# A change to a kernel

A Trainium2 kernel in raw Bass. Each change is traced through the code before it is run; then its result is given, and at the end why.

## The inputs

From the reference program:

~~~python
D_MODEL = 1024
BATCH = 1
SEQ = 256
DEPTH = 1
MEM_LEN = 256
DA_HEADS = 4
DA_HEAD_DIM = 64
DA_V_DIM = 2 * DA_HEAD_DIM
DA_QK_WIDTH = DA_HEADS * 2 * DA_HEAD_DIM
DA_WIDTH = DA_HEADS * DA_V_DIM
RW_HEADS = 4
RW_HEAD_DIM = 64
RW_WIDTH = RW_HEADS * RW_HEAD_DIM
RW_DECAY_LORA = 64
RW_AAA_LORA = 64
RW_GATE_LORA = 128
RW_COLS = 3 * RW_WIDTH + RW_DECAY_LORA + RW_AAA_LORA + RW_GATE_LORA
MEM_HEADS = 4
MEM_HEAD_DIM = 64
MEM_WIDTH = MEM_HEADS * MEM_HEAD_DIM
D_MIX = DA_WIDTH + RW_WIDTH + MEM_WIDTH
D_IN = 2 * DA_QK_WIDTH + DA_WIDTH + RW_COLS + MEM_WIDTH
Q_BLOCK = 128
N_GROUPS = 4
EXPERTS_PER_GROUP = 4
N_EXPERTS = N_GROUPS * EXPERTS_PER_GROUP
TOP_K_IN_GROUP = 2
D_EXPERT = 512
RMS_EPS = 1e-6
RW_GN_EPS = 64e-5
MASK_VALUE = -1e30
DEPTH_2 = 2
HEAD_DIM = 64
N_HEADS = D_MODEL // HEAD_DIM
A_HEADS = N_HEADS // 2
A_BRANCHES = ((128, 1), (512, 4), (2048, 16))
B_HEADS = N_HEADS - A_HEADS
B_Q_RANK = D_MODEL // 4
IDX_HEADS = 8
IDX_DIM = 32
TOPK_MAX = 256
def setup_inputs(seed=0):
    out = dict(first_inputs(seed))
    for name, value in second_inputs(seed + 1).items():
        if name != "x":
            out[name + "_2"] = value
    return out
def setup_inputs(seed=0):
    import zlib
    import numpy as np
    out = dict(_drawn_inputs(seed))
    spreads = {}
    factors = {'da_lambda_q2': 2.722,
     'da_lambda_k2': 22.514,
     'rw_w2': 22.561,
     'rw_k_k': 23.313,
     'rw_k_a': 3.92,
     'rw_gn_w': 18.435,
     'rw_gn_b': 29.231,
     'mem_norm': 7.357,
     'mem_q_norm': 7.652,
     'mem_k_norm': 8.0,
     'b_group_router': 15.965,
     'b_expert_router': 30.75,
     'final_g_2': 23.823,
     'hyb_cq_g_2': 49.007,
     'swa_sinks_2': 11.321,
     'da_q_norm': 8.0,
     'da_k_norm': 5.717,
     'da_lambda_q1': 46.376,
     'da_lambda_k1': 64.0,
     'da_subln': 6.274,
     'ffn_norm': 6.031,
     'norm_g_2': 2.695,
     'rel_bias_table_2': 3.867}
    for name, (base, spread) in spreads.items():
        noise = np.random.default_rng([zlib.crc32(name.encode()), seed]).standard_normal(out[name].shape)
        drawn = base * np.exp(spread * noise) if base else spread * noise
        out[name] = jnp.asarray(drawn.astype(out[name].dtype))
    for name, factor in factors.items():
        out[name] = (out[name] * factor).astype(out[name].dtype)
    return out
~~~

## The kernel

This version passes the check below. Parts that the changes do not touch are left out, as marked.

~~~python
from contextlib import ExitStack
import numpy as np
import concourse.bass as bass
from concourse import mybir
F32 = mybir.dt.float32
F32R = mybir.dt.float32r
I32 = mybir.dt.int32
ALU = mybir.AluOpType
ACT = mybir.ActivationFunctionType
AX = mybir.AxisListType
P = 128
S = 256
T = S // P
D = 1024
KD = D // P
HD = 64
SLOT_TILES = 3
SLOT = KD * SLOT_TILES * P
GU = 2 * KD * P
PIECES = {"a": (0, GU // 2), "b": (GU // 2, GU), "d": (GU, SLOT)}
PIECE_STEPS = {lo // (SLOT_TILES * P): part_ for part_, (lo, _) in PIECES.items()}
BIG = 1e30
GONE = -3e38
D_FF, D_EXPERT, N_EXPERTS = 2816, 512, 16
FF_TILES = D_FF // P
EXPERT_TILES = D_EXPERT // P
MOE_TILES = N_EXPERTS * EXPERT_TILES
GROUPS = 4
GROUP_TILES = MOE_TILES // GROUPS
N_RW, N_QKV, N_MEM, N_OUT, N_HYB, N_SWA = 3, 5, 2, 3, 8, 4
RW_TILES = (6, 7, 2, 3, 0, 1, 4, 5)
RW0 = 0
QKV0 = RW0 + N_RW
# ... lines 34 to 44 left out
N_SLOTS = FFD0 + FF_TILES
PCOL = {}
# ... lines 47 to 50 left out
PCOLS = sum(n for _, n in PCOL.values())
PROW = {}
for _name, _n in (("gn_w", 256), ("gn_b", 256), ("b_router", 20), ("sinks", 16), ("final_g", 1024)):
    PROW[_name] = sum(n for _, n in PROW.values()), _n
PROWS = sum(n for _, n in PROW.values())
SMALLW = {}
for _name, _n in (("w2a2", 256), ("g2", 256), ("router", 160), ("wq", 1536)):
    SMALLW[_name] = sum(n for _, n in SMALLW.values()), _n
SMALLWS = sum(n for _, n in SMALLW.values())
LEVELS = (1, 2, 4, 8, 16, 32, 64)
CONSTS = {}
# ... lines 62 to 65 left out
CONSTW = sum(n for _, n in CONSTS.values())
DA_SLOPES = [2.0 ** (-8.0 * (h + 1) / 4) for h in range(4)]
KAPPA = float(np.exp(-0.5))
LAM_INIT = 0.8 - 0.6
RMS_EPS = 1e-6
TOP_ROUNDS = S // 4 // 8
RW_GN_EPS = 64e-5
def block_program(nc, wstream, x_in, mem_in, pos_in, pos_cols_in, pcol_in, prow_in, smallw_in, const_in, table_in, bias_lookup_in,
                  bias_dram, out):
    ctx = ExitStack()
    with ctx:
        def sb(name, shape, dt=F32):
            return ctx.enter_context(nc.sbuf_tensor(name, shape, dt))
        sems = {}
        def S_(name):
            if name not in sems:
                sems[name] = ctx.enter_context(nc.semaphore(name))
            return sems[name]
        raw = sb("raw", [P, 2, SLOT])
        w_hi = sb("w_hi", [P, 2, SLOT], F32R)
        w_lo = sb("w_lo", [P, 2, SLOT], F32R)
# ... lines 87 to 100 left out
        ps = ctx.enter_context(nc.psum_tensor("ps", [P, 8, 512], F32))
        def at(kb, *shape):
            n = int(np.prod(shape))
            o = int(kb * 256)
            assert o + n <= arena_kb * 256
            v = arena[:, o:o + n]
            names = "abcd"[:len(shape)]
            if len(shape) > 1:
                v = v.rearrange(f"p ({' '.join(names)}) -> p {' '.join(names)}", **dict(zip(names[1:], shape[1:])))
            return v
        def part(table, of, name):
            o, n = table[name]
            return of[:, o:o + n]
        def pc(name):
            return part(PCOL, pcol, name)
        def pr(name):
            return part(PROW, prow, name)
        def cst(name):
            return part(CONSTS, const, name)
        def sw(name):
            return part(SMALLW, smallw, name)
        ident = cst("ident")
        taken = [0]
        def stats(n):
            o = taken[0]
            taken[0] += n
            assert taken[0] <= 256
            return stat[:, o:o + n]
# ... lines 129 to 131 left out
        minus_half = stats(2)
# ... lines 133 to 160 left out
        two = {name: at(8 + 2 * i if i < 8 else 16 + 2 * i, 2, S) for i, name in enumerate(
            ("sig", "cum", "cumx", "a", "kk0", "sq", "kkn", "kp", "b", "tmp", "e0", "e1", "e2"))}
        rw_ar = at(60, 2, T, 2, P)
        rw_b, rw_k, rw_rk = at(64, 2, S), at(66, 2, S), at(68, 2, S)
# ... lines 165 to 195 left out
        def rts(*shape):
            n = int(np.prod(shape))
            o = rt_taken[0]
            rt_taken[0] += n
            v = at(4, 1024)[:, o:o + n]
            return v if len(shape) == 1 else v.rearrange("p (a b) -> p a b", b=shape[1])
# ... lines 202 to 221 left out
        def n_dest(view, c):
            return lambda t, w: view[:, t, c:c + w]
# ... lines 224 to 244 left out
            n_first = [j for j, it in enumerate(tiles) if it[0] != "T"]
# ... lines 246 to 263 left out
        def side_job(n, t):
            return T * (n - QKV0) + t
# ... lines 266 to 286 left out
        DA_UNITS = 8
        QUAD = 4
        def pv_place(u):
            return ps[:, 6 + u // QUAD % 2, P * (u % QUAD):P * (u % QUAD) + P]
        def by_token(v, t):
            return v.rearrange("p (j t e) -> p j t e", t=T, e=P)[:, :, t, :]
        def g_of(i):
            return pc("norm_g")[:, 8 * i:8 * i + 8]
# ... lines 295 to 306 left out
        def turned(c, k):
            bank = 6 + k // 2 % 2 if c == 1 else 4 + k // 2
            return ps[:, bank, S * (k % 2):S * (k % 2) + S]
        ffs = [(MOE0, MOE_TILES, 0), (FFA0, FF_TILES, MOE_TILES), (FFB0, FF_TILES, MOE_TILES + FF_TILES),
               (FFC0, FF_TILES, MOE_TILES + 2 * FF_TILES), (FFD0, FF_TILES, MOE_TILES + 3 * FF_TILES)]
        def plus(value, i, per):
            return value if i is None else i * per + value
        def ff_loop(eng, tile, tiles, unroll=None):
            unroll = unroll or (EXPERT_TILES if tiles == MOE_TILES else 2)
            tile(0)
            tile(1)
            with eng.Fori(0, (tiles - 4) // unroll) as i:
                for j in range(unroll):
                    tile(2 + j, i, unroll)
            tile(tiles - 2)
            tile(tiles - 1)
        def group_tiles(eng, tile, flush):
            for g in range(GROUPS):
                ff_loop(eng, lambda f, i=None, per=0: tile(g, f, i, per), GROUP_TILES, EXPERT_TILES)
                if g % 2:
                    flush(g)
        block = ctx.enter_context(nc.Block())
        @block.sync
        def _(sp):
            def load(part_, slot, n, i=None):
                lo, hi = PIECES[part_]
                src = wstream[n, :, lo:hi] if i is None else wstream[bass.ds(2 * i + n, 1), :, lo:hi].rearrange(
                    "o p n -> (o p) n")
                if n >= 2:
                    sp.wait_ge(S_(f"hi_{part_}"), plus(n - 1, i, 2))
                    sp.wait_ge(S_(f"lo_{part_}"), plus(n - 1, i, 2))
                sp.dma_start(raw[:, slot, lo:hi], src).then_inc(S_(f"raw_{part_}{slot}"), 16)
            for t in range(T):
                sp.dma_start(x_res[:, t, :], x_in[P * t:P * t + P, :]).then_inc(S_(f"x_loaded{t}"), 16)
            for n in range(2):
                for part_ in PIECES:
                    load(part_, n, n)
            load("a", 0, 2)
            load("b", 0, 2)
# ... lines 346 to 355 left out
            sp.wait_ge(S_("out_written"), 16 * T)
        @block.gpsimd
        def _(pool):
            def inverse_rms(i):
                pool.wait_ge(S_("ssq_ready"), i + 1)
                if i:
                    pool.wait_ge(S_("xs_ready"), i)
                    pool.wait_ge(S_("xs1_ready"), i)
                nc.gpsimd.tensor_scalar(meansq, ssq, RMS_EPS, None, ALU.add).then_inc(S_("meansq_ready"), 1)
                pool.wait_ge(S_("meansq_ready"), i + 1)
                nc.gpsimd.tensor_tensor(rstd, meansq, minus_half, ALU.pow).then_inc(S_("rstd_ready"), 1)
            pool.dma_start(tab[0:34, :], table_in).then_inc(S_("tab_loaded"), 16)
            pool.dma_start(oh[0:34], bias_lookup_in).then_inc(S_("tab_loaded"), 16)
            nc.gpsimd.memset(minus_half, -0.5).then_inc(S_("pool_const"), 1)
            pool.wait_ge(S_("pool_const"), 1)
            inverse_rms(0)
            pool.wait_ge(S_("raw_d0"), 16)
            pool.dma_start(const[:, P:CONSTW], const_in[:, P:CONSTW]).then_inc(S_("const_loaded"), 16)
            at_wq, at_gain = SMALLW["wq"][0], PROW["final_g"][0]
            pool.dma_start(smallw[:, 0:at_wq], smallw_in[:, 0:at_wq]).then_inc(S_("smallw_loaded"), 16)
            pool.dma_start(prow[:, 0:at_gain], prow_in[0:at_gain].partition_broadcast(P)).then_inc(S_("prow_loaded"), 16)
            pool.dma_start(posi[:, 0:S], pos_in[0:1, :].rearrange("a s -> (a s)").partition_broadcast(P)
                           ).then_inc(S_("pos_loaded"), 16)
            pool.dma_start(posi[:, S:S + T], pos_cols_in).then_inc(S_("pos_loaded"), 16)
            pool.wait_ge(S_("l1t_ready"), 2)
            pool.wait_ge(S_("elem_done"), 1)
            for i, lvl in enumerate(LEVELS[1:]):
                if i >= 2:
                    pool.wait_ge(S_("inv_prod"), 2 * i - 2)
                m = cst("level_t")[:, P * (i + 1):P * (i + 2)].unsqueeze(1).broadcast_to([P, 8, P])
                nc.gpsimd.tensor_tensor(levt[i % 2], l1t, m, ALU.mult).then_inc(S_("lev_ready"), 1)
            pool.wait_ge(S_("inv_mm"), 2 * (len(LEVELS) - 1))
            pool.dma_start(mem_sb[:, :, :], mem_in.rearrange("(t p) d -> p t d", p=P)).then_inc(S_("mem_loaded"), 16)
            inverse_rms(1)
            pool.wait_ge(S_("att_scores"), 1)
            for v in range(2):
                row = vec_sb[0:16, v, P - 1:P]
                pool.dma_start(bias_dram[v], bass.AP(row.tensor, row.offset, [list(row.ap[0]), [-1, P], [1, 3 * P]])
                               ).then_inc(S_("vec_stored"), 16)
            pool.wait_ge(S_("att_out"), ATT1[1] // QUAD)
            pool.dma_start(smallw[:, at_wq:SMALLWS], smallw_in[:, at_wq:SMALLWS]).then_inc(S_("smallw_loaded"), 16)
            pool.dma_start(prow[:, at_gain:PROWS], prow_in[at_gain:PROWS].partition_broadcast(P)).then_inc(
                S_("prow_loaded"), 16)
            for i in (2, 3):
                inverse_rms(i)
            pool.wait_ge(S_("vec_stored"), 32)
            pool.wait_ge(S_("y_added"), 2)
            pool.dma_start(zb, bias_dram[0].rearrange("h p c -> p h c")).then_inc(S_("bias_loaded"), 16)
            inverse_rms(4)
            pool.wait_ge(S_("bias_loaded"), 16)
            pool.wait_ge(S_("key_mask"), T)
            for u in range(*ATT3):
                un = units[u]
                w = un["nk"] * P
                if u - ATT3[0] >= 2:
                    pool.wait_ge(S_("att_max"), u - 1)
                nc.gpsimd.tensor_tensor(bz[:, u % 2, :, 0:w], un["z"],
                                        smask[:, un["t"], 0:w].unsqueeze(1).broadcast_to([P, 2, w]), ALU.add
                                        ).then_inc(S_("att_bz"), 1)
            pool.wait_ge(S_("att_out"), ATT3[1] // QUAD)
# ... lines 416 to 420 left out
        def _(act):
            step = [0]
            def link(ins):
                step[0] += 1
                ins.then_inc(S_("act_step"), 1)
                act.wait_ge(S_("act_step"), step[0])
            def split_hi(n, part_, i=None, per=0):
                slot = n % 2
                lo, hi = PIECES[part_]
                if n >= 2:
                    act.wait_ge(S_(f"{part_}_used"), plus(n - 1, i, per))
                act.wait_ge(S_(f"raw_{part_}{slot}"), plus(16 * (n // 2 + 1), i, 8 * per))
                nc.scalar.activation(w_hi[:, slot, lo:hi], raw[:, slot, lo:hi], ACT.Copy).then_inc(
                    S_(f"hi_{part_}"), 1)
            def proj(n, evacuate=True):
                if n + 1 < N_SLOTS and n >= OUT0:
                    for part_ in PIECES:
                        split_hi(n + 1, part_)
                if not evacuate:
                    return
                act.wait_ge(S_("d_used"), n + 1)
                pair, n_first, places = psum_places(n)
                last = None
                groups = []
                for j, it, views in places:
                    if it[0] == "T":
                        groups.append((it[1], views[0]))
                    elif it[0] == "W":
                        groups += [(it[1][:, t, :], views[t][:, 0:8]) for t in range(T)]
                    else:
                        groups += [(it[1][:, t, it[2]:it[2] + P], views[t]) for t in range(T)]
                for dst, src in groups:
                    last = nc.scalar.activation(dst, src, ACT.Copy)
                last.then_inc(S_("evacuated"), 1)
            def split_all(n):
                for part_ in PIECES:
                    split_hi(n, part_)
            def side_out(n, t):
                act.wait_ge(*((S_("d_used"), n + 1) if t else (S_("side_psum"), n - QKV0 + 1)))
                tiles = side[n]
                for view in {id(v): v for v, _ in tiles}.values():
                    cols = [c for v, c in tiles if v is view]
                    j = [v is view for v, _ in tiles].index(True)
                    w = P * len(cols)
                    ins = nc.scalar.activation(view[:, t, cols[0]:cols[0] + w], ps[:, 6 + t, P * j:P * j + w], ACT.Copy)
                ins.then_inc(S_("side_out"), 1)
            def norm(c, wait=None):
                norm_squares(c, wait)
                norm_hi(c)
# ... lines 470 to 500 left out
            def exp_unit(u):
                un = units[u]
                w = un["nk"] * P
                act.wait_ge(S_("att_max"), u + 1)
                for m in range(2):
                    ins = nc.scalar.activation(se[:, u % 4, m, 0:w], se[:, u % 4, m, 0:w], ACT.Exp,
                                               bias=nmax[:, u % 4, m:m + 1], accum_out=den[:, u % 8, m:m + 1])
                ins.then_inc(S_("att_exp"), 1)
                if un["kind"] == "c" and u % QUAD == QUAD - 1:
                    at_ = u % 8 - (QUAD - 1)
                    act.wait_ge(S_("sink_max"), (u - ATT4[0]) // QUAD + 1)
                    nc.scalar.activation(esink[:, at_:at_ + QUAD], nsink, ACT.Exp).then_inc(S_("sink_exp"), 1)
            def evac_unit(u):
                un = units[u]
                nb = un["nk"] * (1 if un["kind"] == "da" else 2)
                act.wait_ge(S_("att_tr"), u + 1)
                if u >= 2:
                    act.wait_ge(S_("att_pv"), u - 1)
                nc.scalar.activation(pt[:, u % 2, 0:nb].rearrange("p b t -> p (b t)"), ps[:, 4 + u % 2, 0:nb * P],
                                     ACT.Copy).then_inc(S_("att_pt"), 1)
            def attention(u0, u1):
                for i in range(u0, u1 + 3):
                    if u0 <= i - 2 < u1:
                        evac_unit(i - 2)
                    if i < u1:
                        exp_unit(i)
            def feed_forward(n0, tiles, f0):
                def tile(f, i=None, per=0):
                    n = n0 + f
                    if n + 1 < N_SLOTS:
                        split_hi(n + 1, "a", i, per)
                        split_hi(n + 1, "b", i, per)
                    act.wait_ge(S_("b_used"), plus(n + 1, i, per))
                    if f0 + f >= 2:
                        act.wait_ge(S_("h_ready"), plus(f0 + f - 1, i, per))
                    nc.scalar.activation(silu[:, f % 2, :], ps[:, 4 + f % 2, 0:S], ACT.Silu).then_inc(
                        S_("silu_ready"), 1)
                    if n + 1 < N_SLOTS:
                        split_hi(n + 1, "d", i, per)
                ff_loop(act, tile, tiles)
            def gather(pair):
                for q in range(4):
                    act.wait_ge(S_("pick_psum"), 4 * pair + q + 1)
                    for k in (2 * q, 2 * q + 1):
                        ins = nc.scalar.activation(xT_hi[:, k, :], ps[:, 4 + q, S * (k % 2):S * (k % 2) + S],
                                                   ACT.Copy, scale=norms[3]["gain"][:, k:k + 1])
                    ins.then_inc(S_("pick_hi"), 1)
            def experts_by_group():
                gather(0)
                act.wait_ge(S_("sel_t_psum"), 1)
                nc.scalar.activation(sel_t.rearrange("p g s -> p (g s)"), ps[:, 0:2, :].rearrange("p b s -> p (b s)"),
                                     ACT.Copy)
                nc.scalar.activation(gate_pl, ps[:, 2, 0:16], ACT.Copy).then_inc(S_("places_ready"), 1)
                def h_hi_part(F, i=None, per=0):
                    b = F % 2
                    act.wait_ge(S_("ht_psum"), plus(F + 1, i, per))
                    if F >= 2:
                        act.wait_ge(S_("d_used"), plus(MOE0 + F - 1, i, per))
                    nc.scalar.activation(h_hi[:, b, 0:P], ps[:, 6 + b, 0:P], ACT.Copy).then_inc(S_("ht_hi"), 1)
                def evac(g):
                    act.wait_ge(S_("d_used"), MOE0 + GROUP_TILES * (g + 1))
                    nc.scalar.activation(y_grp[:, g, :], ps[:, 2 * (g % 2):2 * (g % 2) + 2, :].rearrange(
                        "p b s -> p (b s)"), ACT.Copy).then_inc(S_("y_grp_ready"), 1)
                def tile(g, f, i, per):
                    F = GROUP_TILES * g + f
# ... lines 566 to 578 left out
                def flush(g):
                    h_hi_part(GROUP_TILES * (g + 1) - 1)
                    evac(g)
                    if g == 1:
                        gather(1)
# ... lines 584 to 590 left out
            norm(0)
            split_all(RW0 + 1)
            proj(RW0)
            split_all(RW0 + 2)
            act.wait_ge(S_("rw_mixed"), 1)
            nc.scalar.activation(rw_tanh[0:64, :], rw_x[0:64, 6, :], ACT.Tanh)
            nc.scalar.activation(rw_sg, rw_x[:, 7, :], ACT.Sigmoid).then_inc(S_("rw_act_in"), 1)
            act.wait_ge(S_("lam_sum"), 1)
            act.wait_ge(S_("const_loaded"), 16)
            nc.scalar.activation(lame, ps[:, 0, 0:2], ACT.Exp).then_inc(S_("lam_exp"), 1)
            act.wait_ge(S_("vec_psum"), 1)
            nc.scalar.activation(vec_sb[0:16].rearrange("p v j -> p (v j)"),
                                 ps[0:16, 1:3, :].rearrange("p v j -> p (v j)"), ACT.Copy).then_inc(S_("vec_ready"), 1)
            proj(RW0 + 1)
            act.wait_ge(S_("rw_lora"), 1)
            for j in range(2):
                nc.scalar.activation(two["sig"][:, j, :], ps[:, 0, S * j:S * j + S], ACT.Sigmoid, bias=pc("w0")[:, j:j + 1])
            for j in range(2):
                ins = nc.scalar.activation(two["a"][:, j, :], ps[:, 1, S * j:S * j + S], ACT.Sigmoid,
                                           bias=pc("a0")[:, j:j + 1])
            ins.then_inc(S_("rw_sig"), 1)
            split_all(QKV0)
            proj(RW0 + 2)
            act.wait_ge(S_("rw_kksum"), 1)
            nc.scalar.activation(two["sq"].rearrange("p j s -> p (j s)"), ps[:, 3, :], ACT.Sqrt).then_inc(S_("rw_kknorm"), 1)
            nc.scalar.activation(g_tok.rearrange("p t s -> p (t s)"), ps[:, 2, :], ACT.Copy).then_inc(S_("g_ready"), 1)
            act.wait_ge(S_("rw_cum"), 1)
            for j in range(2):
                for c in range(T):
                    w = slice(P * c, P * c + P)
                    q = 2 * j + c
                    nc.scalar.activation(two["e1"][:, j, w], two["cum"][:, j, w], ACT.Exp, scale=-KAPPA,
                                         bias=mid[:, q:q + 1])
                    nc.scalar.activation(two["e2"][:, j, w], two["cum"][:, j, w], ACT.Exp, scale=KAPPA,
                                         bias=nmid[:, q:q + 1])
                    nc.scalar.activation(two["e0"][:, j, w], two["cumx"][:, j, w], ACT.Exp, scale=-KAPPA,
                                         bias=mid[:, q:q + 1])
            nc.scalar.activation(fac, fac, ACT.Exp, scale=-KAPPA).then_inc(S_("rw_exp"), 1)
            side_out(QKV0, 0)
            split_all(QKV0 + 1)
            side_out(QKV0, 1)
            act.wait_ge(S_("rw_tok"), 1)
            nc.scalar.activation(v_tok.rearrange("p t s -> p (t s)"), ps[:, 4, :], ACT.Copy)
            nc.scalar.activation(b_tok, ps[:, 5, 0:S], ACT.Copy)
            nc.scalar.activation(k_tok, ps[:, 5, S:2 * S], ACT.Copy)
            nc.scalar.activation(rk_sum.rearrange("p t h -> p (t h)"), ps[:, 3, 0:8], ACT.Copy).then_inc(S_("tok_ready"), 1)
            for c in range(T):
                act.wait_ge(S_("rw_gram"), c + 1)
                for i in range(2):
                    ins = nc.scalar.activation(
                        l1t[:, 4 * c + i:4 * c + 4:2, :],
                        ps[:, i, :].rearrange("p (j a t) -> p j a t", j=2, a=2)[:, :, 0, :], ACT.Copy)
                ins.then_inc(S_("l1t_ready"), 1)
                if c == 0:
                    split_all(QKV0 + 2)
                side_out(QKV0 + 1, c)
            side_out(QKV0 + 2, 0)
            for i in range(len(LEVELS) - 1):
                for g in range(T):
                    act.wait_ge(S_("inv_prod"), 2 * i + g + 1)
                    if i:
                        act.wait_ge(S_("inv_mm"), 2 * i - 1 + g)
                    nc.scalar.activation(prod[:, 4 * g:4 * g + 4].rearrange("p u t -> p (u t)"), ps[:, g, :], ACT.Copy
                                         ).then_inc(S_("prod_ready"), 1)
                if i < len(PIECES):
# ... lines 656 to 660 left out
            act.wait_ge(S_("rw_var"), 1)
            nc.scalar.activation(rw_st[:, 8:16], rw_st2[:, 0:8], ACT.Sqrt, bias=RW_GN_EPS, scale=1.0 / HD).then_inc(
                S_("rw_gnstd"), 1)
            side_out(QKV0 + 3, 1)
# ... lines 665 to 672 left out
            act.wait_ge(S_("qk_ss"), 1)
            nc.scalar.activation(hss[:, 0:32], hss[:, 0:32], ACT.Sqrt, bias=RMS_EPS, scale=1.0 / HD).then_inc(S_("qk_std"), 1)
            for t in range(T):
                side_out(MEM0 + 1, t)
            act.wait_ge(S_("head_ss"), 1)
            nc.scalar.activation(hss[:, 32:48], hss[:, 32:48], ACT.Sqrt, bias=RMS_EPS, scale=1.0 / HD).then_inc(
                S_("head_std"), 1)
            act.wait_ge(S_("qk_tr"), 1)
# ... lines 681 to 685 left out
            nc.scalar.activation(mqT.rearrange("p j s -> p (j s)"), ps[:, 4, :], ACT.Copy, scale=mqgain)
            nc.scalar.activation(mkT.rearrange("p j s -> p (j s)"), ps[:, 5, :], ACT.Copy, scale=pc("mem_k")).then_inc(
                S_("qk_ready"), 1)
            attention(*ATT1)
            act.wait_ge(S_("head_ss"), 2)
            nc.scalar.activation(hss[:, 0:8], hss[:, 0:8], ACT.Sqrt, bias=RMS_EPS, scale=1.0 / P).then_inc(
                S_("head_std"), 1)
            norm(2)
# ... lines 694 to 703 left out
            with act.Else():
                for b in range(8):
                    act.wait_ge(S_("gate_psum"), b + 1)
                    nc.scalar.activation(gate_b[:, 2 * b:2 * b + 2, :].rearrange("p e s -> p (e s)"), ps[:, b % 2, :],
                                         ACT.Copy).then_inc(S_("gate_ready"), 1)
                feed_forward(*ffs[0])
            act.wait_ge(S_("vec_stored"), 32)
# ... lines 711 to 715 left out
            act.wait_ge(S_("cq_ss"), 1)
            nc.scalar.activation(hss[:, 0:2], hss[:, 0:2], ACT.Sqrt, bias=RMS_EPS, scale=1.0 / S).then_inc(
                S_("head_std"), 1)
            act.wait_ge(S_("cq_tr"), 1)
# ... lines 720 to 723 left out
            nc.scalar.activation(h_qbT.rearrange("p j s -> p (j s)"), ps[:, 5:7, :].rearrange("p b s -> p (b s)"), ACT.Copy)
            nc.scalar.activation(qiT.rearrange("p j s -> p (j s)"), ps[:, 7, :], ACT.Copy).then_inc(S_("qb_ready"), 1)
            for t in range(T):
                act.wait_ge(S_("idx_psum"), t + 1)
# ... lines 728 to 756 left out
        def _(dve):
            step = [0]
            tt, ts, stt = nc.vector.tensor_tensor, nc.vector.tensor_scalar, nc.vector.scalar_tensor_tensor
            def link(ins):
                step[0] += 1
                ins.then_inc(S_("dve_step"), 1)
                dve.wait_ge(S_("dve_step"), step[0])
            def split_lo(n, part_, i=None, per=0):
                slot = n % 2
                lo, hi = PIECES[part_]
                dve.wait_ge(S_(f"hi_{part_}"), plus(n + 1, i, per))
                tt(w_lo[:, slot, lo:hi], raw[:, slot, lo:hi], w_hi[:, slot, lo:hi].bitcast(F32), ALU.subtract
                   ).then_inc(S_(f"lo_{part_}"), 1)
            def split_all(n):
                for part_ in PIECES:
                    split_lo(n, part_)
            def proj(n, residual=False):
                if n + 1 < N_SLOTS:
                    split_all(n + 1)
                if residual:
                    dve.wait_ge(S_("d_used"), n + 1)
                    pair, n_first, places = psum_places(n)
                    w = len(places) * P
                    c = places[0][1][2]
                    for t in range(T):
                        ins = tt(x_res[:, t, c:c + w], ps[:, pair + t, 0:w], x_res[:, t, c:c + w], ALU.add)
                    ins.then_inc(S_("evacuated"), 1)
            def norm(c):
                norm_scale(c)
                norm_lo(c)
            def norm_scale(c):
                n = norms[c]
                if n["norm"]:
                    dve.wait_ge(S_("rstd_ready"), normed[c] + 1)
                    ts((mem_sb if c == 1 else scaled)[:, 0, :], n["src"][:, 0, :], rstd[:, 0:1], None, ALU.mult).then_inc(
                        S_("xs_ready"), 1)
            def norm_lo(c):
                n = norms[c]
                if c == 0:
                    split_lo(0, "a")
                for q in range(4):
                    if c == 0 and q in (1, 3):
                        split_lo(0, "b" if q == 1 else "d")
                    dve.wait_ge(S_("xt_hi"), 4 * c + q + 1)
                    for k in (2 * q, 2 * q + 1):
                        ins = stt(xT_lo[:, k, :], turned(c, k), n["gain"][:, k:k + 1], xT_hi[:, k, :].bitcast(F32),
                                  ALU.mult, ALU.subtract)
                    ins.then_inc(S_("xt_lo"), 1)
            def max_unit(u):
# ... lines 806 to 822 left out
                link(ins)
                nc.vector.tensor_reduce(nmax[:, r], dst, AX.X, ALU.max, negate=True).then_inc(S_("att_max"), 1)
                if un["kind"] == "c" and r == QUAD - 1:
                    dve.wait_ge(S_("att_max"), u + 1)
# ... lines 827 to 832 left out
            def combine_unit(u):
                w, r = units[u]["nk"] * P, u % 4
                dve.wait_ge(S_("att_exp"), u + 1)
                link(nc.vector.reciprocal(rden[:, u % 2], den[:, u % 8]))
                link(tt(nlam1, rden[:, u % 2, 1:2], nlam, ALU.mult))
                link(ts(se[:, r, 0, 0:w], se[:, r, 0, 0:w], rden[:, u % 2, 0:1], None, ALU.mult))
                stt(se[:, r, 0, 0:w], se[:, r, 1, 0:w], nlam1, se[:, r, 0, 0:w], ALU.mult, ALU.add).then_inc(
                    S_("att_comb"), 1)
# ... lines 841 to 864 left out
            def attention(u0, u1, rounds=()):
                for i in range(u0, u1 + 4):
                    if i < u1:
                        max_unit(i)
                    if u0 <= i - 1 < u1 and units[i - 1]["kind"] == "da":
                        combine_unit(i - 1)
                    for r in rounds[2 * (i - u0):2 * (i - u0) + 2] if i < u1 else rounds[2 * (u1 - u0):]:
                        top_round(*r)
                    if i >= u1:
                        rounds = ()
                    if u0 <= i - 4 < u1 and (i - 4) % QUAD == QUAD - 1:
                        out_quad(i - 4)
            def top_round(t, r):
                w = P * (t + 1)
                s_ = sc[:, t, 0:w]
                src = s_ if r == 0 else scw[:, 0:w]
                link(nc.vector.max(m8, src))
                link(nc.vector.match_replace(scw[:, 0:w], m8, src, GONE))
                if r == TOP_ROUNDS - 1:
                    link(tt(smask[:, t, 0:w], scw[:, 0:w], s_, ALU.is_equal))
                    ts(smask[:, t, 0:w], smask[:, t, 0:w], -BIG, None, ALU.mult).then_inc(S_("key_mask"), 1)
            def feed_forward(n0, tiles, f0, index):
                gated = index == 0
                def tile(f, i=None, per=0):
# ... lines 889 to 904 left out
                    dve.wait_ge(S_("h_full"), plus(f0 + f + 1, i, per))
                    tt(h_lo[:, b, :], h32[:, b, :], h_hi[:, b, :].bitcast(F32), ALU.subtract).then_inc(S_("h_ready"), 1)
                    if n + 1 < N_SLOTS:
                        split_lo(n + 1, "d", i, per)
# ... lines 909 to 915 left out
            def gather(pair):
                for q in range(4):
                    dve.wait_ge(S_("pick_hi"), 4 * pair + q + 1)
                    for k in (2 * q, 2 * q + 1):
                        ins = stt(xT_lo[:, k, :], ps[:, 4 + q, S * (k % 2):S * (k % 2) + S],
                                  norms[3]["gain"][:, k:k + 1], xT_hi[:, k, :].bitcast(F32), ALU.mult, ALU.subtract)
                    ins.then_inc(S_("pick_lo"), 1)
            def experts_by_group():
# ... lines 924 to 930 left out
                def h_lo_part(F, i=None, per=0):
                    b = F % 2
                    dve.wait_ge(S_("ht_hi"), plus(F + 1, i, per))
                    tt(h_lo[:, b, 0:P], ps[:, 6 + b, 0:P], h_hi[:, b, 0:P].bitcast(F32), ALU.subtract).then_inc(
                        S_("h_ready"), 1)
                def tile(g, f, i, per):
                    F = GROUP_TILES * g + f
# ... lines 938 to 954 left out
                def flush(g):
                    h_lo_part(GROUP_TILES * (g + 1) - 1)
                    if g == 1:
                        gather(1)
# ... lines 959 to 966 left out
            dve.wait_ge(S_("pcol_loaded"), 16)
            ts(qgain, pc("da_q"), HD ** -0.5, None, ALU.mult)
            ts(mqgain, pc("mem_q"), HD ** -0.5, None, ALU.mult)
            nc.vector.memset(mixgain[:, 4:8], 1.0)
            nc.vector.memset(onegain, 1.0)
            for h in range(4):
                ts(mixgain[:, h:h + 1], pc("subln"), 1.0 - LAM_INIT, None, ALU.mult)
            tt(lamp, pc("lam_q"), pc("lam_k"), ALU.mult).then_inc(S_("setup_done"), 1)
            norm(0)
            split_all(RW0 + 1)
            def shift(*tiles):
                for i, k in enumerate(tiles):
                    tt(rw_d[:, i, 1:S], rw_x[:, k, 0:S - 1], rw_x[:, k, 1:S], ALU.subtract)
                    ins = ts(rw_d[:, i, 0:1], rw_x[:, k, 0:1], -1.0, None, ALU.mult)
                link(ins)
                for i, k in enumerate(tiles):
                    ins = stt(rw_x[:, k, :], rw_d[:, i, :], pc("mu")[:, k:k + 1], rw_x[:, k, :], ALU.mult, ALU.add)
                return ins
            dve.wait_ge(S_("evacuated"), evac_until(RW0))
            shift(6, 7).then_inc(S_("rw_mixed"), 1)
            dve.wait_ge(S_("rw_mixed"), 1)
            link(shift(2))
            split_all(RW0 + 2)
            dve.wait_ge(S_("evacuated"), evac_until(RW0 + 1))
            link(shift(3))
            r_, k_ = rw_x[:, 0:2, :], rw_x[:, 2:4, :]
            for j in range(2):
                ins = ts(two["kk0"][:, j, :], k_[:, j, :], pc("k_k")[:, j:j + 1], None, ALU.mult)
            link(ins)
            tt(two["sq"], two["kk0"], two["kk0"], ALU.mult).then_inc(S_("rw_kksq"), 1)
            link(shift(0, 1))
            split_all(QKV0)
            dve.wait_ge(S_("lam_exp"), 1)
            link(tt(nlam, lame[:, 1:2], lame[:, 0:1], ALU.subtract))
            link(ts(nlam, nlam, -LAM_INIT, None, ALU.add))
            dve.wait_ge(S_("rw_sig"), 1)
            for j in range(2):
                for c in range(T):
                    w = slice(P * c, P * c + P)
                    ins = nc.vector.tensor_tensor_scan(two["cum"][:, j, w], cst("ones"), two["sig"][:, j, w], 0.0,
                                                       ALU.mult, ALU.add)
            link(ins)
            tt(two["cumx"], two["cum"], two["sig"], ALU.subtract)
            half = P // 2 - 1
            for j in range(2):
                for c in range(T):
                    q = 2 * j + c
                    m = two["cum"][:, j, P * c + half:P * c + half + 1]
                    ts(mid[:, q:q + 1], m, KAPPA, None, ALU.mult)
                    ts(nmid[:, q:q + 1], m, -KAPPA, None, ALU.mult)
                link(tt(fac[:, j:j + 1], two["cum"][:, j, P - 1:P], two["cum"][:, j, half:half + 1], ALU.subtract))
                ins = tt(fac[:, j:j + 1], fac[:, j:j + 1], two["cum"][:, j, P + half:P + half + 1], ALU.add)
            ins.then_inc(S_("rw_cum"), 1)
            dve.wait_ge(S_("evacuated"), evac_until(RW0 + 2))
            link(shift(4, 5))
            dve.wait_ge(S_("rw_kknorm"), 1)
            link(ts(two["sq"], two["sq"], 1e-12, None, ALU.max))
            link(nc.vector.reciprocal(two["tmp"], two["sq"]))
            tt(two["kkn"], two["kk0"], two["tmp"], ALU.mult)
            for j in range(2):
                ins = ts(two["kp"][:, j, :], two["a"][:, j, :], 1.0, pc("k_a")[:, j:j + 1], ALU.subtract, ALU.mult)
            link(ins)
            link(stt(two["kp"], two["kp"], 1.0, k_, ALU.add, ALU.mult))
            for j in range(2):
                stt(rw_rk[:, j, :], r_[:, j, :], pc("r_k")[:, j:j + 1], two["kp"][:, j, :], ALU.mult, ALU.mult)
            link(tt(two["b"], two["kkn"], two["a"], ALU.mult))
            dve.wait_ge(S_("rw_exp"), 1)
            for c in range(T):
                w = slice(P * c, P * c + P)
                tt(rw_ar[:, :, c, 0, :], two["kkn"][:, :, w], two["e0"][:, :, w], ALU.mult)
                tt(rw_ar[:, :, c, 1, :], r_[:, :, w], two["e1"][:, :, w], ALU.mult)
            tt(rw_b, two["b"], two["e2"], ALU.mult)
            tt(rw_k, two["kp"], two["e2"], ALU.mult).then_inc(S_("elem_done"), 1)
            split_all(QKV0 + 1)
            for c in range(T):
                if c:
                    split_all(QKV0 + 2)
                dve.wait_ge(S_("rw_gram"), c + 1)
                for a_bank, i in ((2, 0), (2, 1), (0, 0), (0, 1)):
                    u = slice(4 * c + i, 4 * c + 4, 2)
                    if (a_bank, i) == (0, 0):
                        dve.wait_ge(S_("l1t_ready"), c + 1)
                    def masked(dst, bank, a, mask):
                        src = ps[:, bank, :].rearrange("p (j a t) -> p j a t", j=2, a=2)[:, :, a, :]
                        return tt(dst[:, u, :], src, cst(mask).unsqueeze(1).broadcast_to([P, 2, P]), ALU.mult)
                    if a_bank == 2:
                        masked(l2t, 2 + i, 0, "strict_t")
                        masked(m2t, 2 + i, 1, "lower_t")
                        tt(inv[:, u, :], ps[:, 4 + i, 0:2 * P].rearrange("p (j t) -> p j t", j=2),
                           cst("level1").unsqueeze(1).broadcast_to([P, 2, P]), ALU.mult)
                    else:
                        ins = masked(m1t, i, 1, "lower_t")
                ins.then_inc(S_("gram_masked"), 1)
            dve.wait_ge(S_("gram_masked"), T)
            eye8 = ident.unsqueeze(1).broadcast_to([P, 8, P])
            tt(inv, eye8, inv, ALU.subtract)
            dve.wait_ge(S_("l1t_ready"), 2)
            link(tt(invt, l1t, cst("level_t")[:, 0:P].unsqueeze(1).broadcast_to([P, 8, P]), ALU.mult))
            for g in range(T):
                v = invt[:, 4 * g:4 * g + 4]
                tt(v, eye8[:, 0:4], v, ALU.subtract).then_inc(S_("inv_ready"), 1)
            for i in range(len(LEVELS) - 1):
                for g in range(T):
                    dve.wait_ge(S_("inv_mm"), 2 * i + g + 1)
                    for mat, bank in ((inv, 2), (invt, 4)):
                        if mat is invt or i < len(LEVELS) - 2:
                            v = mat[:, 4 * g:4 * g + 4].rearrange("p u t -> p (u t)")
                            ins = tt(v, v, ps[:, bank + g, :], ALU.subtract)
                    ins.then_inc(S_("inv_ready"), 1)
                if i < len(PIECES):
                    split_lo(QKV0 + 3, "abd"[i])
            for c in range(T):
                dve.wait_ge(S_("rw_rhs"), c + 1)
# ... lines 1080 to 1082 left out
                dve.wait_ge(S_("rw_u"), c + 1)
                ts(u_sb, ps[:, 2, 0:4 * HD].rearrange("p (h e) -> p h e", h=4), -1.0, None, ALU.mult).then_inc(
                    S_("u_ready"), 1)
                if c == 0:
# ... lines 1087 to 1186 left out
            def wide(v, n):
                return v.unsqueeze(2).broadcast_to([P, T, n])
# ... lines 1189 to 1200 left out
            for m, hot in ((rt_m1, rt_h1), (rt_m2, rt_h2)):
# ... lines 1202 to 1206 left out
                link(stt(rt_em, hot, -3 * BIG, rt_em, ALU.mult, ALU.add))
            tt(rt_d21, rt_m2, rt_m1, ALU.subtract).then_inc(S_("route_top"), 1)
            dve.wait_ge(S_("cum_psum"), 1)
            link(nc.vector.tensor_copy(rt_cum.rearrange("p a b -> p (a b)"), ps[:, 2, 0:12]))
# ... lines 1211 to 1281 left out
        def _(pe):
            mm = nc.tensor.matmul
            def mm3(out_, stat_, mov, start, stop):
                a = mm(out_, stat_[0], mov[0], start=start, stop=False)
                b = mm(out_, stat_[0], mov[1], start=False, stop=False)
                c = mm(out_, stat_[1], mov[0], start=False, stop=stop)
                return a, b, c
            def flip(out_, in_):
                return nc.tensor.transpose(out_, in_, ident)
            steady = xT_hi.rearrange("p k s -> p (k s)")
            def keep_busy(out_, n):
                for _ in range(n):
                    mm(out_, xT_hi[:, 0, 0:P], steady[:, 0:out_.shape[1]], start=True, stop=True)
# ... lines 1295 to 1318 left out
            def transposed(c, k):
                if c is not None and k % 2 == 0:
                    pe.wait_ge(S_("xt_lo"), 4 * c + k // 2 + 1)
            def proj(n, c=None):
                q = proj_index[n]
                if q >= 2:
                    pe.wait_ge(S_("evacuated"), q - 1)
                pair, n_first, places = psum_places(n)
                s = n % 2
                wv = [w[:, s, :].rearrange("p (k c) -> p k c", k=KD) for w in (w_hi, w_lo)]
                jobs = []
                if n_first:
                    c0, w = n_first[0] * P, len(n_first) * P
                    for t in range(T):
                        jobs.append([(ps[:, pair + t, 0:w], [x[:, k, P * t:P * t + P] for x in (xT_hi, xT_lo)],
                                      [v[:, k, c0:c0 + w] for v in wv]) for k in range(KD)])
                for j, it, views in places:
                    if it[0] == "T":
                        jobs.append([(views[0], [v[:, k, P * j:P * j + P] for v in wv],
                                      [x[:, k, :] for x in (xT_hi, xT_lo)]) for k in range(KD)])
                for i, job in enumerate(jobs):
                    for k, (o, st, mv) in enumerate(job):
                        if not i and k in PIECE_STEPS:
                            for half in ("hi", "lo"):
                                pe.wait_ge(S_(f"{half}_{PIECE_STEPS[k]}"), n + 1)
                        transposed(None if i else c, k)
                        last = mm3(o, st, mv, k == 0, k == KD - 1)
                last[0].then_inc(S_("a_used"), 1)
                last[1].then_inc(S_("b_used"), 1)
                last[2].then_inc(S_("d_used"), 1)
# ... lines 1349 to 1366 left out
            def scores_unit(u):
                un = units[u]
                w, t = un["nk"] * P, un["t"]
                if u >= 2:
                    pe.wait_ge(S_("att_max"), u - 1)
                for m in range(2):
                    o = slice(HD * m, HD * m + HD)
                    ins = mm(ps[:, 2 * (u % 2) + m, 0:w], un["q"][o, P * t:P * t + P], un["k"][o, 0:w], start=True,
                             stop=True)
                ins.then_inc(S_("att_scores"), 1)
            def trans_unit(u):
                un = units[u]
                da = un["kind"] == "da"
                pe.wait_ge(S_("att_comb" if da else "att_exp"), u + 1)
                if u >= 2:
                    pe.wait_ge(S_("att_pt"), u - 1)
                for m in range(1 if da else 2):
                    for kb in range(un["nk"]):
                        b = m * un["nk"] + kb
                        ins = flip(ps[:, 4 + u % 2, P * b:P * b + P], se[:, u % 4, m, P * kb:P * kb + P])
                ins.then_inc(S_("att_tr"), 1)
# ... lines 1388 to 1401 left out
            def attention(u0, u1):
                for i in range(u0, u1 + 3):
                    if i < u1:
                        scores_unit(i)
                    if u0 <= i - 2 < u1:
                        trans_unit(i - 2)
                    if u0 <= i - 3 < u1:
                        pv_unit(i - 3)
            def feed_forward(n0, tiles, f0, call):
# ... lines 1411 to 1424 left out
                def tile(f, i=None, per=0):
# ... lines 1426 to 1430 left out
                    for g in range(2):
                        if not g or not by_k:
                            for part_ in "ab" if by_k else "ab"[g]:
                                pe.wait_ge(S_(f"hi_{part_}"), plus(n + 1, i, per))
                                pe.wait_ge(S_(f"lo_{part_}"), plus(n + 1, i, per))
                        for k in range(KD):
                            transposed(None if f or g else call, k)
# ... lines 1438 to 1449 left out
            def gather(pair):
                for q in range(4):
                    for k in (2 * q, 2 * q + 1):
                        for t in range(T):
                            ins = mm(ps[:, 4 + q, S * (k % 2):S * (k % 2) + S], scaled[:, t, P * k:P * k + P],
                                     sel[:, t, S * pair:S * pair + S], start=t == 0, stop=t == T - 1)
                    ins.then_inc(S_("pick_psum"), 1)
            def experts_by_group():
# ... lines 1458 to 1468 left out
                def turn(F, i=None, per=0):
                    pe.wait_ge(S_("h_full"), plus(F + 1, i, per))
                    flip(ps[:, 6 + F % 2, 0:P], h32[:, F % 2, 0:P]).then_inc(S_("ht_psum"), 1)
# ... lines 1472 to 1485 left out
                def tile(g, f, i, per):
                    F = GROUP_TILES * g + f
# ... lines 1488 to 1492 left out
                    for k in range(KD):
                        if f == 0 and g % 2 == 0 and k % 2 == 0:
                            pe.wait_ge(S_("pick_lo"), 4 * (g // 2) + k // 2 + 1)
                        if k % (KD // 2) == 0:
                            part_ = "b" if k else "a"
                            if k and (g % 2 or f):
                                turn(F - 1, i, per)
                            pe.wait_ge(S_(f"hi_{part_}"), plus(n + 1, i, per))
                            pe.wait_ge(S_(f"lo_{part_}"), plus(n + 1, i, per))
                        *_, ins = mm3(ps[:, 4 + b, 0:2 * P],
                                      [x[:, k, P * (g % 2):P * (g % 2) + P] for x in (xT_hi, xT_lo)],
# ... lines 1504 to 1509 left out
                def flush(g):
                    F = GROUP_TILES * (g + 1) - 1
                    turn(F)
                    down(F, False, True)
                    if g == 1:
                        gather(1)
# ... lines 1516 to 1550 left out
            side_proj(QKV0, 1)
            pe.wait_ge(S_("elem_done"), 1)
            pe.wait_ge(S_("evacuated"), evac_until(RW0 + 2))
            for j in range(2):
# ... lines 1555 to 1749 left out
def _tiles(w, n):
    return [w[:, P * j:P * j + P].reshape(KD, P, P).transpose(1, 0, 2) for j in range(n)]
def _projection_slots(out, at, tiles):
    for i, tile in enumerate(tiles):
        view = out[at + i // SLOT_TILES].reshape(P, KD, SLOT_TILES * P)
        view[:, :, P * (i % SLOT_TILES):P * (i % SLOT_TILES) + P] = tile
def _ff_slots(out, at, gate, up, down, by_k=False):
    n = gate.shape[1] // P
    v = out[at:at + n]
    for g, w in enumerate((gate, up)):
        pair = v[:, :, 0:GU].reshape(n, P, KD, 2, P)[:, :, :, g] if by_k else v[:, :, 0:GU].reshape(n, P, 2, KD, P)[:, :, g]
        pair[...] = w.reshape(KD, P, n, P).transpose(2, 1, 0, 3)
    v[:, :, GU:] = down.reshape(n, P, D)
def _columns(a, n):
    return a.reshape(n, P).T
def _bucket(d):
    d = np.maximum(d, 0)
    large = 16 + (np.log(np.maximum(d, 1).astype(np.float32) / np.float32(16)) / np.float32(np.log(128.0))
                  * np.float32(16)).astype(np.int32)
    return np.where(d < 16, d, np.minimum(large, 31))
def _constants():
    c = np.zeros((P, CONSTW), np.float32)
    def put(name, v):
        o, n = CONSTS[name]
        c[:, o:o + n] = v
# ... lines 1775 to 1778 left out
    def level(m, row, col):
        return (row // (2 * m) == col // (2 * m)) & (row % (2 * m) >= m) & (col % (2 * m) < m)
# ... lines 1781 to 1787 left out
    put("desc16", np.tile(np.arange(16, 0, -1), T)[None, :])
    put("iota", np.arange(P)[None, :])
    put("desc4", np.tile(np.arange(4, 0, -1), T)[None, :])
    return c
def _bias_lookup():
    d = 255 - np.arange(512)
    v = np.zeros((34, 2, 512), np.float32)
    v[_bucket(d), :, np.arange(512)] = 1.0
    count = ((d <= 128).astype(int) + (d % 4 == 0) + (d % 16 == 0)) * (d >= 0)
    v[32, 0] = np.where(count > 0, np.log(np.maximum(count, 1)), -BIG)
    v[33, 0] = np.where(d >= 0, 0.0, -BIG)
    v[32:34, 1] = np.where((d >= 0) & (d < P), 0.0, -BIG)
    return v
def kernel(**inputs):
# ... lines 1802 to 1830 left out
    def put(name, v):
        at, n = PCOL[name]
        pcol[:v.shape[0], at:at + n] = v
# ... lines 1834 to 1859 left out
    for name, v in arrays.items():
        v = _np.ascontiguousarray(v)
        feed[f"in_{name}"] = v
        args.append(nc.dram_tensor(f"in_{name}", v.shape, _mybir.dt.from_np(v.dtype), kind="ExternalInput").ap())
    args.append(nc.dram_tensor("bias_tiles", (2, 16, P, 3 * P), F32, kind="Internal").ap())
    args.append(nc.dram_tensor("out", (S, D), F32, kind="ExternalOutput").ap())
# ... lines 1866 to 1869 left out
~~~

## The check

Each version is built for the chip and then run in the instruction-level simulator with its race detector on. The run must end, and the outputs must be finite and agree with the reference within bounds. A version can fail by a data race, a semaphore race, a deadlock, NaN or inf, wrong values, a read of memory that it has not written, or a refusal by the build. The simulator fills memory that was never written with NaN and refuses most reads of bytes that still belong to an earlier tile.

## Change 1, to the kernel above

~~~diff
--- before.py
+++ after.py
@@ -377,6 +377,15 @@
             pool.dma_start(posi[:, 0:S], pos_in[0:1, :].rearrange("a s -> (a s)").partition_broadcast(P)
                            ).then_inc(S_("pos_loaded"), 16)
             pool.dma_start(posi[:, S:S + T], pos_cols_in).then_inc(S_("pos_loaded"), 16)
+            for part_, (lo, hi) in PIECES.items():
+                pool.wait_ge(S_(f"hi_{part_}"), QKV0 + 1)
+                nc.gpsimd.tensor_tensor(w_lo[:, QKV0 % 2, lo:hi], raw[:, QKV0 % 2, lo:hi],
+                                        w_hi[:, QKV0 % 2, lo:hi].bitcast(F32), ALU.subtract).then_inc(S_(f"lo_{part_}"), 1)
+            pool.wait_ge(S_("rw_kknorm"), 1)
+            nc.gpsimd.tensor_scalar(two["sq"], two["sq"], 1e-24, None, ALU.max).then_inc(S_("kk_floor"), 1)
+            pool.wait_ge(S_("kk_floor"), 1)
+            nc.gpsimd.tensor_tensor(two["tmp"], two["sq"], minus_half.unsqueeze(2)[:, :, 0:1].broadcast_to([P, 2, S]),
+                                    ALU.pow).then_inc(S_("rw_kkinv"), 1)
             pool.wait_ge(S_("l1t_ready"), 2)
             pool.wait_ge(S_("elem_done"), 1)
             for i, lvl in enumerate(LEVELS[1:]):
@@ -612,7 +621,7 @@
             split_all(QKV0)
             proj(RW0 + 2)
             act.wait_ge(S_("rw_kksum"), 1)
-            nc.scalar.activation(two["sq"].rearrange("p j s -> p (j s)"), ps[:, 3, :], ACT.Sqrt).then_inc(S_("rw_kknorm"), 1)
+            nc.scalar.activation(two["sq"].rearrange("p j s -> p (j s)"), ps[:, 3, :], ACT.Copy).then_inc(S_("rw_kknorm"), 1)
             nc.scalar.activation(g_tok.rearrange("p t s -> p (t s)"), ps[:, 2, :], ACT.Copy).then_inc(S_("g_ready"), 1)
             act.wait_ge(S_("rw_cum"), 1)
             for j in range(2):
@@ -995,7 +1004,6 @@
             link(ins)
             tt(two["sq"], two["kk0"], two["kk0"], ALU.mult).then_inc(S_("rw_kksq"), 1)
             link(shift(0, 1))
-            split_all(QKV0)
             dve.wait_ge(S_("lam_exp"), 1)
             link(tt(nlam, lame[:, 1:2], lame[:, 0:1], ALU.subtract))
             link(ts(nlam, nlam, -LAM_INIT, None, ALU.add))
@@ -1019,25 +1027,28 @@
             ins.then_inc(S_("rw_cum"), 1)
             dve.wait_ge(S_("evacuated"), evac_until(RW0 + 2))
             link(shift(4, 5))
-            dve.wait_ge(S_("rw_kknorm"), 1)
-            link(ts(two["sq"], two["sq"], 1e-12, None, ALU.max))
-            link(nc.vector.reciprocal(two["tmp"], two["sq"]))
-            tt(two["kkn"], two["kk0"], two["tmp"], ALU.mult)
             for j in range(2):
                 ins = ts(two["kp"][:, j, :], two["a"][:, j, :], 1.0, pc("k_a")[:, j:j + 1], ALU.subtract, ALU.mult)
             link(ins)
             link(stt(two["kp"], two["kp"], 1.0, k_, ALU.add, ALU.mult))
             for j in range(2):
                 stt(rw_rk[:, j, :], r_[:, j, :], pc("r_k")[:, j:j + 1], two["kp"][:, j, :], ALU.mult, ALU.mult)
+            dve.wait_ge(S_("rw_exp"), 1)
+            for c in range(T):
+                w = slice(P * c, P * c + P)
+                tt(rw_ar[:, :, c, 1, :], r_[:, :, w], two["e1"][:, :, w], ALU.mult)
+            tt(rw_k, two["kp"], two["e2"], ALU.mult)
+            dve.wait_ge(S_("rw_kkinv"), 1)
+            link(tt(two["kkn"], two["kk0"], two["tmp"], ALU.mult))
             link(tt(two["b"], two["kkn"], two["a"], ALU.mult))
             dve.wait_ge(S_("rw_exp"), 1)
             for c in range(T):
                 w = slice(P * c, P * c + P)
                 tt(rw_ar[:, :, c, 0, :], two["kkn"][:, :, w], two["e0"][:, :, w], ALU.mult)
-                tt(rw_ar[:, :, c, 1, :], r_[:, :, w], two["e1"][:, :, w], ALU.mult)
-            tt(rw_b, two["b"], two["e2"], ALU.mult)
-            tt(rw_k, two["kp"], two["e2"], ALU.mult).then_inc(S_("elem_done"), 1)
-            split_all(QKV0 + 1)
+            tt(rw_b, two["b"], two["e2"], ALU.mult).then_inc(S_("elem_done"), 1)
+            for part_ in PIECES:
+                dve.wait_ge(S_(f"lo_{part_}"), QKV0 + 1)
+                split_lo(QKV0 + 1, part_)
             for c in range(T):
                 if c:
                     split_all(QKV0 + 2)
~~~

### Trace

1. Hunks in order.
- Pool, after the `posi` loads: three subtracts write `w_lo[:, 1, lo:hi]` (QKV0 = 3, slot 1) after `hi_{part_}` reaches 4, each incrementing `lo_{part_}`. Then come a floor of `two["sq"]` at 1e-24 (`kk_floor`) and a pow into `two["tmp"]` (`rw_kkinv`).
- ACT: bank 3 goes to `two["sq"]` with Copy instead of Sqrt.
- DVE: `split_all(QKV0)` is removed.
- DVE: the `rw_kknorm` wait, max and reciprocal go. `kp`, `rw_rk`, half of `rw_ar` and `rw_k` come earlier. `kkn` waits for `rw_kkinv`, and `elem_done` moves to `rw_b`. `split_lo(4, part_)` first waits for `lo_{part_}` at 4.

2. Are the Pool operands legal? All of them are in SBUF; the sum of squares in bank 3 is read by ACT only. `minus_half` is [P, 2], becomes [P, 2, 1] and broadcasts to [P, 2, 256], the shape of `sq` and `tmp`. Pool already uses `ALU.pow`, `ALU.mult` and a scalar add. The subtract has equal widths on its three operands, and DVE wrote the same F32R destination with the same form. The printed lines show no refusal.

3. Is the arithmetic the same? The old value was 1 / max(sqrt(s), 1e-12). The new one is max(s, 1e-24) ** -0.5. At s = 0 both give 1e12, and 1e-24 is a normal fp32 number. The pow result is finite, and `kk0 * tmp` then equals the old `kkn` up to rounding.

4. Are the Pool pair ordered? The Trainium skill warns that consecutive Pool instructions are no barrier between cores. The floor increments `kk_floor` and Pool waits for 1 before the pow, which closes it. `minus_half` was waited for through `pool_const`. ACT writes `sq` before `rw_kknorm`. DVE's multiply into `sq` was signalled by `rw_kksq`, and ACT writes only after `rw_kksum`, which belongs to the PE sum of those squares; its lines are left out, but that chain is unchanged.

5. Are the moved DVE reads fed? `two["kp"]` is written by a linked `stt` before `tt(rw_k, ...)`. `e1` and `e2` come before `rw_exp`, which is now waited for before both. `r_` was completed by `link(shift(0, 1))`. `kkn` is linked before `b`, and `b` is linked before `rw_b`. `rw_k` sits ahead of `rw_b` on the same FIFO engine. Its completion is covered by `elem_done` in the same manner in which `rw_b` was covered by the increment on `rw_k`.

6. Do addresses collide? From the `two` table: `sq` at 18 KiB, `kkn` at 20, `kp` at 22, `b` at 32, `tmp` at 34, `e0` at 36; `rw_ar` at 60, `rw_k` at 66, `rw_rk` at 68. `tmp` ends at 36, so ACT's concurrent writes of `e0` to `e2` are disjoint. Whether `rw_d` or another view lies over these is in left-out lines, so no finding is drawn.

7. Can the waits form a cycle? ACT reaches `split_all(QKV0)` after `rw_sig` without needing the new Pool work. Pool subtracts, then waits for `rw_kknorm`, which ACT gives after `d_used` 3 and `rw_kksum`. DVE gives `rw_cum` before it waits for `rw_exp`, then waits for `rw_kkinv`. DVE's wait for `lo_a` at 4 needs DVE increments n = 0, 1, 2 and Pool's n = 3, all issued earlier. Pool's later waits for `l1t_ready` and `elem_done` follow its own signals. No printed cycle.

8. Is `w_lo` slot 1 free when Pool writes? `split_hi(3)` waits for `a_used`, `b_used` and `d_used` at 2, meaning that projection 1 finished with slot 1. Pool waits for the resulting hi count of 4. The loader's n = 5 waits for both hi and lo at 4, so `raw` slot 1 is held until the subtract ends, provided that the count means what it should.

9. Does the count still mean that? `lo_a` now has two producers. DVE increments for n = 0, 1, 2; Pool for n = 3; DVE again for n = 4. The n = 4 side is closed by `dve.wait_ge(S_(f"lo_{part_}"), QKV0 + 1)`.

10. The other side: is Pool's n = 3 increment after DVE's n = 2 increment? Pool's only wait here is hi at 4. ACT's `split_hi(3)` waits for `a_used` 2 and `raw_a1` 32. `a_used` 2 implies lo at 2, since projection 1 waits for n + 1 = 2. The load of n = 3 waits for hi and lo at 2 also. None of these needs lo at 3. ACT has also passed `lam_sum`, `vec_psum`, `d_used` 2 and `rw_lora`. DVE's `rw_mixed` comes before `link(shift(2))` and before `split_all(RW0 + 2)`, so it gives nothing about n = 2.

11. By hand: lo_a = 2, and DVE is still in `shift(2)` or held up before `split_lo(2, "a")`. ACT finishes hi for n = 3, Pool subtracts and lo_a becomes 3. PE's `proj(RW0 + 2)` waits for `lo_a` at n + 1 = 3 and passes, while slot 0 still holds n = 0's lo weights. The loader's n = 4, which also waits for 3, could overwrite `raw` slot 0 too. In the old code one FIFO engine made every lo increment, which excluded this.

12. Could something unprinted close it? Only if PE ran `proj(RW0 + 2)` before the matmuls behind `rw_lora`, which would carry lo at 3 to ACT. Those PE lines are left out. ACT handles `rw_lora` before evacuating projection 2, which fits the opposite order but does not prove it. The printed waits supply no order.

13. Weighing: arithmetic, operands, link chain and liveness close. The open place is `lo_a`, `lo_b`, `lo_d` with two unordered producers at counts 3 and 4, where a wait for 3 can be met by the wrong increment. A semaphore race would be met first, with the resulting data race behind it. The remaining doubt is the left-out PE order. The forecast is a semaphore race.

Verdict before the run: it fails with a semaphore race (chance of passing: 41 in 100).

### Result

The version failed with a semaphore race.

~~~text
SemaphoreRace: Pool (I-152) increments semaphore 109:lo_a from 3 to 4 and is not ordered after SP (I-11804)'s wait for it >= 3, which can be met by DVE (I-2495) (incremented it to 3) and also by this update: on hardware the wait may pass after either.
~~~

## Trying a fix

Steps 10 and 11 found it. `I-152` is Pool's n = 3 increment of `lo_a` from 3 to 4; `I-2495` is DVE's n = 2 increment to 3; SP's wait for 3 guards load n = 4. Pool must first wait for the count 3, likewise for `lo_b` and `lo_d`.

~~~diff
--- before.py
+++ after.py
@@ -380,4 +380,5 @@
             for part_, (lo, hi) in PIECES.items():
                 pool.wait_ge(S_(f"hi_{part_}"), QKV0 + 1)
+                pool.wait_ge(S_(f"lo_{part_}"), QKV0)
                 nc.gpsimd.tensor_tensor(w_lo[:, QKV0 % 2, lo:hi], raw[:, QKV0 % 2, lo:hi],
                                         w_hi[:, QKV0 % 2, lo:hi].bitcast(F32), ALU.subtract).then_inc(S_(f"lo_{part_}"), 1)
~~~

Each Pool increment now follows the three DVE increments that a wait for 3 counts; DVE's existing wait for 4 orders n = 4. DVE's n = 2 split needs only hi at 3, which ACT gives before hi at 4, so no printed cycle appears. The remaining risk is a second fault in the moved work, such as Pool's earlier write of `two["tmp"]` over a view in left-out lines. A pass is likely. Chance of passing: 87 in 100.

The patched version passed the check.

The pass bears out the cause and cures the fault. The whole change stays; Pool's three subtracts can no longer run ahead of DVE's n = 2 subtracts. The patched version was not run on a chip. "needs only hi at 3" is too narrow: DVE's queue first waits for `evac_until(RW0)`, which ACT's `proj(RW0)` gives, also before hi at 4. "must" is too strong: a separate semaphore for Pool's subtracts, with their waiters moved to it, could serve too.

## Why change 1 failed

An increment that a wait does not count is safe when it is ordered after that wait, or after the increments that the wait counted; the message's "not ordered after" and "may pass after either" apply this rule. Before the change, every printed `lo_` increment came from DVE, in its queue order, which gave the second order.

The result on a chip could be wrong if DVE lagged: the DMA could overwrite `raw` slot 0 before the n = 2 subtract reads it. The Trainium skill's overview has the engines synchronize only through semaphores.

The trace in hindsight. The forecast was right. Steps 10 and 11 decided it, and they hold. Step 11 put the PE wait first; the message names the loader's wait, which the same step listed second.

Steps 6 and 12 left points to unprinted lines. The failing result settles step 12's doubt as far as the loader is concerned: no hidden order excludes that race. The patched version keeps the moved DVE lines and the Pool floor and pow, and its run ended, so the check accepted those as well. Step 12's "Only if" is too strong: another unprinted wait on the PE ahead of `rw_lora` could have carried the order as well.

To carry over. When one increment of a counted semaphore moves to another engine, check both neighbours, the new producer after the old one's last increment and the old producer's next increment after the new one's. For each wait that does not count it, the later increment must be ordered after that wait or after the increments that the wait counts. Change 1 added such an order only on the DVE side.
